# A change to a kernel

A Trainium2 kernel in raw Bass. Each change is traced through the code before it is run; then its result is given, and at the end why.

## The inputs

From the reference program:

~~~python
D_MODEL = 2048
BATCH = 1
SEQ = 256
DEPTH = 1
N_HEADS = 16
Q_LORA_RANK = 512
KV_LORA_RANK = 512
QK_NOPE_DIM = 128
QK_ROPE_DIM = 64
V_HEAD_DIM = 128
ROPE_THETA = 10000.0
ATTN_WIDTH = N_HEADS * V_HEAD_DIM
Q_BLOCK = 128
POOL_WIDTH = D_MODEL // 2
POOL_WINDOWS = (2, 4, 8, 16)
POOL_GROUPS = len(POOL_WINDOWS)
POOL_GROUP_DIM = POOL_WIDTH // POOL_GROUPS
N_MEM = 256
MEM_HEADS = 4
MEM_HEAD_DIM = D_MODEL // MEM_HEADS
D_FF = 5632
CONV_WIDTH = 3
EPS = 1e-6
IN_SIZES = (Q_LORA_RANK, KV_LORA_RANK, QK_ROPE_DIM, POOL_WIDTH, D_MODEL, D_MODEL)
D_IN = Q_LORA_RANK + KV_LORA_RANK + QK_ROPE_DIM + POOL_WIDTH + 2 * D_MODEL
kernel_name = "hybrid_mla_pool_memxattn_convffn"
_drawn_inputs = setup_inputs
def setup_inputs(seed: int = 0) -> dict:
    key = jax.random.key(seed)
    ks = iter(jax.random.split(key, 40))
    L = DEPTH
    def w(shape, fan_in):
        return jax.random.normal(next(ks), shape, jnp.float32) * fan_in ** -0.5
    def gain(shape):
        return 1.0 + 0.05 * jax.random.normal(next(ks), shape, jnp.float32)
    x = jax.random.normal(next(ks), (BATCH, SEQ, D_MODEL), jnp.float32)
    mem = jax.random.normal(next(ks), (BATCH, N_MEM, D_MODEL), jnp.float32)
    offset = jax.random.randint(next(ks), (BATCH, 1), 0, 4096, jnp.int32)
    positions = (offset + jnp.arange(SEQ, dtype=jnp.int32)[None, :]).astype(jnp.int32)
    return {
        "x": x,
        "mem": mem,
        "positions": positions,
        "g_mix_pre": gain((L, D_MODEL)),
        "w_in": w((L, D_MODEL, D_IN), D_MODEL),
        "g_q_a": gain((L, Q_LORA_RANK)),
        "w_q_b": w((L, Q_LORA_RANK, N_HEADS * (QK_NOPE_DIM + QK_ROPE_DIM)), Q_LORA_RANK),
        "g_kv_a": gain((L, KV_LORA_RANK)),
        "w_kv_b": w((L, KV_LORA_RANK, N_HEADS * (QK_NOPE_DIM + V_HEAD_DIM)), KV_LORA_RANK),
        "w_attn_br": w((L, ATTN_WIDTH, D_MODEL), ATTN_WIDTH),
        "w_pool_grp": w((L, POOL_GROUPS, POOL_GROUP_DIM, POOL_GROUP_DIM), POOL_GROUP_DIM),
        "pool_scale": gain((L, POOL_WIDTH)),
        "w_pool_br": w((L, POOL_WIDTH, D_MODEL), POOL_WIDTH),
        "w_mix_out": w((L, D_MODEL, D_MODEL), D_MODEL),
        "g_mix_post": gain((L, D_MODEL)),
        "g_mem_pre": gain((L, D_MODEL)),
        "g_mem_kv": gain((L, D_MODEL)),
        "w_mem_q": w((L, D_MODEL, D_MODEL), D_MODEL),
        "w_mem_kv": w((L, D_MODEL, 2 * D_MODEL), D_MODEL),
        "w_mem_o": w((L, D_MODEL, D_MODEL), D_MODEL),
        "g_mem_post": gain((L, D_MODEL)),
        "g_ffn_pre": gain((L, D_MODEL)),
        "w_ffn_in": w((L, D_MODEL, 2 * D_FF), D_MODEL),
        "conv_w": w((L, CONV_WIDTH, 2 * D_FF), CONV_WIDTH),
        "conv_b": 0.01 * jax.random.normal(next(ks), (L, 2 * D_FF), jnp.float32),
        "w_ffn_out": w((L, D_FF, D_MODEL), D_FF),
        "g_ffn_post": gain((L, D_MODEL)),
    }
def setup_inputs(seed=0):
    import zlib
    import numpy as np
    out = dict(_drawn_inputs(seed))
    spreads = {}
    factors = {'g_q_a': 7.245, 'g_kv_a': 4.976, 'conv_b': 7.934, 'pool_scale': 7.794}
    for name, (base, spread) in spreads.items():
        noise = np.random.default_rng([zlib.crc32(name.encode()), seed]).standard_normal(out[name].shape)
        drawn = base * np.exp(spread * noise) if base else spread * noise
        out[name] = __import__('jax').numpy.asarray(drawn.astype(out[name].dtype))
    for name, factor in factors.items():
        out[name] = (out[name] * factor).astype(out[name].dtype)
    return out
~~~

## The kernel

This version passes the check below. Parts that the changes do not touch are left out, as marked.

~~~python
from contextlib import ExitStack
import numpy as np
import concourse.bass as bass
from concourse import mybir
ALU = mybir.AluOpType
ACT = mybir.ActivationFunctionType
AX = mybir.AxisListType
F32 = mybir.dt.float32
F32R = mybir.dt.float32r
I32 = mybir.dt.int32
P = 128
NEG = -1.0e30
# ... lines 13 to 15 left out
RAW_SLOTS = 4
AHEAD = 4
CHUNK_IN = 64
WARM_UP = 12
# ... lines 20 to 23 left out
def hybrid_layer(nc, a, out, x3_spill):
    S, D = a["x"].shape[1:]
    TT = S // P
    KD = D // P
# ... lines 28 to 36 left out
    NC = 512
# ... lines 38 to 44 left out
    MSCALE = float(MHD ** -0.5)
    V_LAT = 0
# ... lines 47 to 56 left out
    V_FIN = V_MO + ND * 8
# ... lines 58 to 84 left out
    T_X, T_Q, T_C, T_D, T_Y, T_O = 0, 8, 10, 12, 16, 20
# ... lines 86 to 111 left out
    def sb_two(scope, name, shape):
        with nc.sbuf_tensor(name + "_words", shape, F32R) as words:
            pass
        return sb(scope, name, shape), words
    def sem(name):
        return ctx.enter_context(nc.semaphore(name))
    raw = sb(ctx, "raw", [P, RAW_SLOTS, 2, 2 * NC])
    whi = sb(ctx, "whi", [P, AHEAD, 2 * NC], F32R)
    wlo = sb(ctx, "wlo", [P, AHEAD, 2 * NC], F32R)
    ident = sb(ctx, "ident", [P, P])
    gmix = sb(ctx, "gmix", [P, KD])
# ... lines 123 to 131 left out
    actA = sb(life_a, "actA", [P, 2, KD, S], F32R)
    mixmem = ExitStack()
    actB = sb(mixmem, "actB", [P, 2, KD, S], F32R)
    bufX, bufX_words = sb_two(mixmem, "bufX", [P, TT, D])
# ... lines 136 to 225 left out
                     for t in (asum, asum_words))
    ones = cu[:, 0, 0:P]
    rdiag = cu[:, 1, :].rearrange("p (t s) -> p t s", t=TT)
    k_half = [gp_sb[:, b, :].rearrange("p (h s) -> p h s", h=2) for b in range(TT)]
    mq_sb = kch[:, :, :]
    mk_hi, mk_lo = (t[:, :].rearrange("p (d s) -> p d s", s=S) for t in (kvh, kvl))
    mv_hi, mv_lo = (t[:, :].rearrange("p (b n) -> p b n", n=NC) for t in (kvh, kvl))
    psum = ctx.enter_context(nc.psum_tensor("bank", [P, 8, 512], F32))
    bank = [psum[:, i, :] for i in range(8)]
    acc = bank[0:2]
    tr = bank[2:4]
    sc = bank[4:6]
    at = bank[6:8]
    four = bank[2:4] + bank[6:8]
# ... lines 240 to 246 stand in the diff
    t_filled, t_hi, t_out = sem("t_filled"), sem("t_hi"), sem("t_out")
    at_filled, at_out = sem("at_filled"), sem("at_out")
    x_in = [sem(f"x_in{q}") for q in range(ND)]
    gm_in, g_in, c_in, pos_in = sem("gm_in"), sem("g_in"), sem("c_in"), sem("pos_in")
    ident_ok, consts_ok, pm_ok, pm_step = sem("ident_ok"), sem("consts_ok"), sem("pm_ok"), sem("pm_step")
    part_zero = sem("part_zero")
    sq_done, sum_done, var_done, std_done, rstd_done = (sem(n) for n in (
        "sq_done", "sum_done", "var_done", "std_done", "rstd_done"))
    rope_step, trig_ok, abs_ok, rope_ok, ang_ok = (sem(n) for n in (
        "rope_step", "trig_ok", "abs_ok", "rope_ok", "ang_ok"))
    z_ok, q_filled, q_copied_out, q_sum, k_filled, k_copied_out, k_sum = (sem(n) for n in (
        "z_ok", "q_filled", "q_copied_out", "q_sum", "k_filled", "k_copied_out", "k_sum"))
    s_filled, s_max, s_nmax, s_exp, s_rsum, s_norm = (sem(n) for n in (
        "s_filled", "s_max", "s_nmax", "s_exp", "s_rsum", "s_norm"))
    mp_ok, kpe_zero, kpe_copied = sem("mp_ok"), sem("kpe_zero"), sem("kpe_copied")
    mrg_mul, mrg_ok = sem("mrg_mul"), sem("mrg_ok")
    mem_ok, keys_filled, keys_copied, keys_sum = (sem(n) for n in (
        "mem_ok", "keys_filled", "keys_copied", "keys_sum"))
    mem_in, x_again, gpost_in = sem("mem_in"), sem("x_again"), sem("gpost_in")
    y_gained, res_done = sem("y_gained"), sem("res_done")
    m_filled, m_max, m_nmax, m_exp, m_rsum, m_norm = (sem(n) for n in (
        "m_filled", "m_max", "m_nmax", "m_exp", "m_rsum", "m_norm"))
    mpT_filled, mpT_hi, mpT_out = sem("mpT_filled"), sem("mpT_hi"), sem("mpT_out")
    mq_hi, kv_hi, kv_lo = sem("mq_hi"), sem("kv_hi"), sem("kv_lo")
    spill, x3_in, stored = sem("spill"), sem("x3_in"), sem("stored")
    ga_filled, conv_step, gconv, uconv, gelu_ok, f_mul, f_hi, f_lo = (sem(n) for n in (
        "ga_filled", "conv_step", "gconv", "uconv", "gelu_ok", "f_mul", "f_hi", "f_lo"))
    half_out, sum_step, rdiag_ok, r_filled, r_out = (sem(n) for n in (
        "half_out", "sum_step", "rdiag_ok", "r_filled", "r_out"))
    b_loaded = [sem(f"b_loaded{h}") for h in range(2 * RAW_SLOTS)]
    f_added, xs_step, xs_full, xs_hi, xs_lo, q_copied, y_step = (sem(n) for n in (
# ... lines 278 to 284 left out
    def filled(f):
        return f + 1 if isinstance(f, int) and f < T_Y else f + 1 - 4
# ... lines 287 to 292 left out
    def f32(ap):
        return ap.bitcast(F32)
    def kpe_halves(v):
        both = whi[:, v % AHEAD, 0:8 * ROPE].rearrange("p (k n) -> p k n", n=2 * ROPE)
        src = raw[:, (v // 2) % RAW_SLOTS, v % 2, 0:4 * ROPE].rearrange("p (k n) -> p k n", n=ROPE)
# ... lines 298 to 322 left out
        elif u[2] in BRINGS:
# ... lines 324 to 344 left out
        def load(c, cs, src, n, kts=4):
# ... lines 346 to 445 left out
    def _(pool):
# ... lines 447 to 463 left out
        for g, w in enumerate(WINDOWS):
            for pm, queries in ((pm0, S), (pm1, P)):
# ... lines 466 to 473 left out
                pool.tensor_tensor(pm[:, g, 0:P], pm[:, g, 0:P], ident[:, :], ALU.subtract).then_inc(pm_ok, 1)
# ... lines 475 to 481 left out
        with pool.Fori(0, ND) as i:
            for t in range(TT):
                pool.wait_ge(acc_out[t], U_ATT + 4 * i + 3)
                ya = bufY[:, t, bass.ds(i * NC, NC)]
                pool.tensor_tensor(ya, ya, gp_sb[:, t, :], ALU.mult).then_inc(mp_ok, 1)
        def post(n, y, gain, k, cols=ND):
            pool.wait_ge(gpost_in, 16 * (k + 1))
            for j in range(cols):
                for t in range(TT):
                    pool.wait_ge(sq_done, SQ[n] + 2 * j + t + 1)
                    ya = y[:, t, j * NC:(j + 1) * NC]
                    pool.tensor_tensor(ya, ya, gain[:, j * NC:(j + 1) * NC], ALU.mult).then_inc(y_gained, 1)
# ... lines 494 to 497 left out
    def _(pe):
        def half(t, vs, lhs, kts, n, u, first, last, to=acc):
            s = vs % AHEAD
            if first and to[t] is acc[t] and not (isinstance(u, int) and u == 0):
                pe.wait_ge(acc_out[t], u)
            for kk, k in enumerate(kts):
                hi, lo = lhs(0, k)[:, t * P:(t + 1) * P], lhs(1, k)[:, t * P:(t + 1) * P]
                wh, wl = whi[:, s, kk * n:(kk + 1) * n], wlo[:, s, kk * n:(kk + 1) * n]
                f, l = first and kk == 0, last and kk == len(kts) - 1
                pe.matmul(to[t][:, 0:n], hi, wh, start=f, stop=False)
                pe.matmul(to[t][:, 0:n], hi, wl, start=False, stop=False)
                mm = pe.matmul(to[t][:, 0:n], lo, wh, start=False, stop=l)
            return mm
        def unit(v, vs, lhs, kts, n, u, first, last, to=acc):
            pe.wait_ge(lo_done, v + 1)
            mm = half(0, vs, lhs, kts, n, u, first, last, to)
            if last:
                mm.then_inc(acc0_ready, 1)
            half(1, vs, lhs, kts, n, u, first, last, to).then_inc(w_used, 1)
        def lhsA(part_, k):
            return actA[:, part_, k, :]
        def lhsB(part_, k):
            return actB[:, part_, k, :]
        def t_wait(f):
            if not (isinstance(f, int) and f < 2):
                pe.wait_ge(t_out, f - 1)
        def turn(dst, words):
            return pe.transpose(dst.bitcast(F32R), words, ident_r[:, :])
        def t_fill(f, fs, src, k, banks=tr):
            if banks is tr:
                t_wait(f)
            elif fs >= 4:
                pe.wait_ge(t_out, f - 3)
            for j in range(2):
                for t in range(TT):
                    o = j * S + t * P
                    mm = turn(banks[fs % len(banks)][:, o:o + P], src[:, t, (k + j) * P:(k + j + 1) * P])
            mm.then_inc(t_filled, 1)
        def at_wait(f):
            if not (isinstance(f, int) and f < 2):
                pe.wait_ge(at_out, f - 1)
        pe.wait_ge(ident_ok, 1)
        def keep_warm(times):
            for _ in range(times):
                pe.transpose(sc[0][:, 0:P], ident[:, :], ident[:, :])
        keep_warm(WARM_UP)
        pe.wait_ge(gm_in, 16)
        pe.transpose(sc[1][:, 0:KD], gmrow[:, :], ident[0:KD, 0:KD]).then_inc(at_filled, 1)
        pe.wait_ge(ident_ok, 2)
        def x_fill(k):
            if k == 0:
                pe.wait_ge(x_first, 16)
            elif k == 1 or k % 2 == 0:
# ... lines 551 to 571 stand in the diff
        mm.then_inc(w_used, 1)
        x_fill(2)
        x_fill(3)
        pe.wait_ge(hi_done, V_LAT + 2)
        pe.wait_ge(t_out, T_X + 2)
        for part_ in range(2):
            for t in range(TT):
                products(acc[t], t, V_LAT + 1, lhsA, (2, 3), part_, whi)
        pe.wait_ge(lo_done, V_LAT + 2)
        for t in range(TT):
            mm = products(acc[t], t, V_LAT + 1, lhsA, (2, 3), 0, wlo)
        mm.then_inc(w_used, 1)
        for v in range(16):
            if 1 < v < 8:
                pe.wait_ge(t_out, T_X + v + 1)
            if v > 1:
                unit(V_LAT + v, v, lhsA, (2 * (v % 8), 2 * (v % 8) + 1), NC, U_LAT + v // 8, v % 8 == 0, v % 8 == 7)
            if 0 < v < 5:
                x_fill(v + 3)
# ... lines 591 to 599 left out
        for v in range(16):
            unit(V_POOLIN + v, v, lhsA, (2 * (v % 8), 2 * (v % 8) + 1), NC, U_POOLIN + v // 8, v % 8 == 0, v % 8 == 7)
# ... lines 602 to 604 left out
        def pooled(f):
# ... lines 606 to 612 left out
            mm.then_inc(t_filled, 1)
        pe.wait_ge(pm_ok, 8)
        def kpe_unit(v):
# ... lines 616 to 619 left out
            for kk in range(4):
                both = whi[:, s, kk * 2 * ROPE:(kk + 1) * 2 * ROPE]
                for h in range(2):
                    mm = pe.matmul(acc[0][:, 0:S], both, actA[:, h, 4 * v + kk, :],
                                   start=(v == 0 and kk == 0 and h == 0), stop=(v == 3 and kk == 3 and h == 1))
# ... lines 625 to 641 left out
        for g in range(4):
            pe.wait_ge(lo_done, V_GRP + g + 1)
            pe.wait_ge(t_out, T_D + g + 1)
# ... lines 645 to 659 left out
        with pe.Fori(0, ND // 2) as i:
            for m in range(2):
                for k in range(4):
                    if m == 0:
                        pe.wait_ge(t_out, T_Y + k + 1)
# ... lines 665 to 687 left out
        def pair_job(i, m, k):
# ... lines 689 to 713 left out
            if k == 4:
# ... lines 715 to 723 left out
                mm.then_inc(t_filled, 1)
        with pe.Fori(0, NQ) as i:
            v, u = V_ATT + 24 * i, U_ATT + 4 * i
            for k in range(24):
                if k < 2:
                    if k == 0:
                        pe.wait_ge(t_out, T_O + 2 * i)
# ... lines 731 to 759 left out
        def ya_column(n, job):
            for k in range(8):
                if isinstance(n, int) and n == 0 and k == 6:
                    pe.wait_ge(t_out, T_O + 8)
                unit(V_YA + 8 * n + k, k, lhs_o, (2 * k, 2 * k + 1), NC, U_YA + n, k == 0, k == 7)
                job(k)
        pe.wait_ge(t_out, T_O + 7)
# ... lines 767 to 769 left out
        for k in range(8):
            if k < 6 and k % 2 == 0:
                pe.wait_ge(t_out, T_MRG + k + 2)
            if k == 6:
                pe.wait_ge(t_out, T_MRG + 8)
# ... lines 775 to 807 left out
        pe.wait_ge(t_out, T_MEM + 8)
# ... lines 809 to 817 left out
        def mem_head(n):
            def job(k):
# ... lines 820 to 846 left out
                if k in (5, 6):
# ... lines 848 to 858 left out
                    mm.then_inc(t_filled, 1)
            return job
        pe.wait_ge(t_out, T_X2 + 8)
# ... lines 862 to 864 left out
        pe.wait_ge(t_out, T_MOUT + 6)
        for k in range(8):
            if k == 6:
                mem_head(ND - 1)(6)
            if k >= 6:
                pe.wait_ge(t_out, T_MOUT + k + 1)
# ... lines 871 to 875 left out
        def x3_fill(f):
            j, t = X3_ORDER[f]
            pe.wait_ge(res_done, x3_at(j, t))
            if f >= 4:
                pe.wait_ge(t_out, T_X3 + f - 3)
            for i in range(4):
                mm = turn(four[f % 4][:, i * P:(i + 1) * P], bufX_words[:, t, (4 * j + i) * P:(4 * j + i + 1) * P])
            mm.then_inc(t_filled, 1)
# ... lines 884 to 921 left out
        def ffn_turn(i, first):
            for k in range(4 if first else 0, 16):
                v, kts = V_FIN + k, (2 * k, 2 * k + 1)
                if first and k == 4:
                    pe.wait_ge(t_out, T_X3 + 6)
                    pe.wait_ge(hi_done, v + 1)
# ... lines 928 to 934 left out
                elif first and k == 6:
                    pe.wait_ge(t_hi, 2 * (T_X3 + 7) + 2)
# ... lines 937 to 940 left out
                    pe.wait_ge(t_out, T_X3 + 8)
# ... lines 942 to 958 left out
        for t in range(TT):
            for k in range(4):
                f, v, kts = T_X3 + 2 * t + k // 2, V_FIN + k, (2 * k, 2 * k + 1)
                if (t, k) == (1, 0):
                    pe.wait_ge(t_hi, 2 * f + 2)
                    products(gate[1], 1, v, lhsA, kts, 0, whi, True)
                    products(gate[1], 1, v, lhsA, kts, 0, wlo)
                    pe.wait_ge(t_out, f + 1)
                    mm = products(gate[1], 1, v, lhsA, kts, 1, whi)
                elif (t, k) == (0, 3):
                    pe.wait_ge(hi_done, v + 1)
# ... lines 970 to 973 left out
                else:
                    if k % 2 == 0:
                        pe.wait_ge(t_out, f + 1)
# ... lines 977 to 995 left out
        def plain(n, t, opens, closes):
            p, kp, c = FOUT[n]
            dst = bank[((B11, B12), (B21, B22))[t][c]]
            for kk in range(2):
                hi, lo = (gT[:, h, 2 * kp + kk, t * P:(t + 1) * P] for h in range(2))
                mm = split3(dst, hi, lo, V_FOUT + n, kk, opens and kk == 0, closes and kk == 1)
            return mm
        def formed(n, opens, closes):
            p, g, f = FOUT[n]
            dst = bank[{"w11": Q1, "w21": B11, "w22": B12, "f7": B21, "f4": Q5, "f6": Q6, "f5": Q7}[f]]
            for kk in range(2):
                if f == "w11":
                    hi, lo = (gT[:, h, 4 * g + kk, 0:P] for h in range(2))
                elif f == "w21":
                    hi, lo = (gT[:, h, 4 * g + 2 + kk, 0:P] for h in range(2))
                elif f == "f7":
                    hi, lo = (gT[:, h, 4 * g + 2 + kk, P:S] for h in range(2))
                else:
                    x = XS[{"f4": 0, "f6": 1, "f5": 2, "w22": 3}[f]]
                    hi, lo = (x[:, h, 2 * g + kk, :] for h in range(2))
                mm = split3(dst, hi, lo, V_FOUT + n, kk, opens and kk == 0, closes and kk == 1)
# ... lines 1017 to 1023 left out
        def fout(p, to):
# ... lines 1025 to 1027 left out
            for n in range(START[p], to):
# ... lines 1029 to 1046 left out
                else:
                    for t, b in enumerate(banks_of(n)):
# ... lines 1049 to 1051 left out
        pe.wait_ge(gconv, 2 * NF)
        fout(0, START[1])
        fout(1, NU - 4)
        for n in range(NU - 4, NU):
            pe.wait_ge(lo_done, V_FOUT + n + 1)
            mm = plain(n, 0, False, n == NU - 1)
        mm.then_inc(acc0_ready, 1)
        for n in range(NU - 4, NU):
            mm = plain(n, 1, False, n == NU - 1)
        mm.then_inc(w_used, 4)
    @block.scalar
    def _(act):
        def hi(v, vs):
            if isinstance(v, int) and v >= N_UNITS:
# ... lines 1066 to 1073 stand in the diff
                act.wait_ge(w_used, v - AHEAD + 1)
            if isinstance(v, int) and V_KPE <= v < V_GRP:
                his, _, src = kpe_halves(v)
                act.activation(his, src, ACT.Copy).then_inc(hi_done, 1)
                return
            w = width(v)
            act.activation(whi[:, vs % AHEAD, 0:w], raw[:, c, vs % 2, 0:w], ACT.Copy).then_inc(hi_done, 1)
        def hi_at(base, i, per, k):
            ks = base + k + AHEAD
            c = (ks // 2) % RAW_SLOTS
            if isinstance(i, int):
                v = ks + per * i
                if v < N_UNITS:
                    hi(v, v)
# ... lines 1088 to 1091 left out
            act.activation(whi[:, ks % AHEAD, 0:w], raw[:, c, ks % 2, 0:w], ACT.Copy).then_inc(hi_done, 1)
        def evac(u, v, dst, n=None, width=NC, func=ACT.Copy, src=acc):
            if n is not None:
                act.wait_ge(rstd_done, normed(n))
            for t in range(TT):
# ... lines 1097 to 1100 left out
                scale = 1.0 if n is None else rstd[:, n, t:t + 1]
                act.activation(dst[t], src[t][:, 0:width], func, scale=scale).then_inc(acc_out[t], 1)
        def square(n, k, src, dst=None, squares=sc[0][:, :]):
# ... lines 1104 to 1111 left out
        def square_of(n, t):
            act.wait_ge(sq_done, SQ[n] + 6 + t)
            act.activation(sc[0][:, :], acc[t][:, :], ACT.Square,
# ... lines 1115 to 1118 left out
        def t_split(f, fs, dst, scale=None, ready=None, banks=tr, gains=gcol):
            if ready is None:
                act.wait_ge(t_filled, filled(f))
            else:
                act.wait_ge(w_used, ready)
            for j in range(2):
                act.activation(dst[j], banks[fs % len(banks)][:, j * S:(j + 1) * S], ACT.Copy,
                               scale=1.0 if scale is None else gains[:, scale + j:scale + j + 1]).then_inc(t_hi, 1)
        def at_copy(f, fs, dst, width=512, parts=P):
            act.wait_ge(at_filled, f + 1)
            act.activation(dst, at[fs % 2][0:parts, 0:width], ACT.Copy).then_inc(at_out, 1)
        act.dma_start(gmrow[:, :], a["g_mix_pre"][0].rearrange("(k p) -> k p", p=P)).then_inc(gm_in, 16)
        act.wait_ge(ident_ok, 1)
        act.activation(ident_r[:, :], ident[:, :], ACT.Copy).then_inc(ident_ok, 1)
        act.wait_ge(at_filled, 1)
        act.activation(gmix[:, :], sc[1][:, 0:KD], ACT.Copy).then_inc(at_out, 1)
# ... lines 1135 to 1142 stand in the diff
        act.wait_ge(part_zero, 1)
        for k in range(16):
            if k < 4:
                x_split(k + 4)
            if k in (6, 15):
                evac(U_LAT + k // 8, V_LAT + 8 * (k // 8) + 7, [zlat[:, k // 8, t, :] for t in range(TT)], N_X)
            if k == 5:
                root(N_X)
            hi_at(V_LAT, 0, 16, k)
            if k == 0:
                act.wait_ge(x_first, 16)
            if k < 4:
                act.wait_ge(x_in[k], 16)
                for t in range(TT):
# ... lines 1157 to 1182 left out
        for k in range(8):
            if k == 3:
                act.wait_ge(w_used, V_KPE + 4)
                act.activation(kpe_raw[:, :], acc[0][:, 0:S], ACT.Copy).then_inc(kpe_copied, 1)
            if k >= 4:
                g = k - 4
                t_split(T_Y + g, g, [actB[:, 0, KP + 2 * g + j, :] for j in range(2)], G_POOL + 2 * g,
                        V_GRP + g + 1, banks=four)
            if k == 4:
                act.wait_ge(acc0_ready, U_KPE + 1)
                for t in range(TT):
                    act.activation(kpe_two[:, t, :], acc[1][:, t * P:(t + 1) * P], ACT.Copy,
                                   scale=rstd[:, N_X, t:t + 1]).then_inc(acc_out[t], 1)
# ... lines 1196 to 1207 left out
        def heads_out(first_filled, nth, v, dst, copied):
            for b in range(2):
# ... lines 1210 to 1213 left out
                act.activation(dst[b], psum[:, 2 + 2 * b:4 + 2 * b, 0:S], ACT.Copy).then_inc(copied, 1)
# ... lines 1215 to 1263 left out
        def branch_out(u, n, v, dst, y):
            for t in range(TT):
# ... lines 1266 to 1269 left out
                act.activation(dst[t], acc[t][:, :], ACT.Copy).then_inc(acc_out[t], 1)
# ... lines 1271 to 1276 left out
        def column(base, u, n, dst, norm, job, y=None, ahead=()):
# ... lines 1278 to 1292 left out
        act.wait_ge(t_out, T_O + 8)
# ... lines 1294 to 1322 left out
        def keys_column(n, job):
            first = FIRST[1 - n % 2]
            for k in range(8):
                if k == 7:
                    for b in range(2):
# ... lines 1328 to 1331 left out
                        act.activation(memk[:, 4 * n + 2 * b:4 * n + 2 * b + 2, :],
                                       psum[:, first[b]:first[b] + 2, 0:S], ACT.Copy).then_inc(keys_copied, 1)
# ... lines 1334 to 1345 left out
        def mem_head(n):
            def job(k):
                if k == 0:
                    for b in range(2):
                        act.wait_ge(at_filled, A_MQ + 2 * n + b + 1)
                        act.activation(mqr[:, 0, 2 * b:2 * b + 2, :].rearrange("p k s -> p (k s)"),
                                       at[(A_MQ + b) % 2][:, :], ACT.Copy).then_inc(mq_hi, 1)
                if k == 2:
                    act.wait_ge(m_nmax, n + 1)
                    for t in range(TT):
                        act.activation(mp_sb[:, t, :], sc[0][:, t * S:(t + 1) * S], ACT.Exp, bias=mnmax[:, t:t + 1],
                                       scale=MSCALE, accum_out=msum[:, t:t + 1]).then_inc(m_exp, 1)
                if k == 4:
                    act.wait_ge(mpT_filled, n + 1)
                    act.activation(mpr[:, 0, :, :], sc[1][:, :].rearrange("p (b s) -> p b s", b=2),
                                   ACT.Copy).then_inc(mpT_hi, 1)
                if k == 3:
                    act.activation(mv_hi, memv[:, :, bass.ds(n * NC, NC)], ACT.Copy).then_inc(kv_hi, 1)
# ... lines 1364 to 1366 left out
                if k == 7 and not (isinstance(n, int) and n == ND - 1):
                    act.activation(mk_hi, memk[:, bass.ds(4 * n + 4, 4), :], ACT.Copy).then_inc(kv_hi, 1)
            return job
        def first_keys(k):
            if k == 7:
                act.wait_ge(keys_sum, 2 * ND)
                act.activation(mk_hi, memk[:, 0:4, :], ACT.Copy).then_inc(kv_hi, 1)
# ... lines 1374 to 1388 left out
        def x3_split(f):
            j, t = X3_ORDER[f]
            act.wait_ge(t_filled, filled(T_X3 + f))
            for i in range(4):
                op = act.activation(actA[:, 0, 4 * j + i, t * P:(t + 1) * P], four[f % 4][:, i * P:(i + 1) * P],
                                    ACT.Copy, scale=gcol[:, G_FFN + 4 * j + i:G_FFN + 4 * j + i + 1])
                if i % 2 == 1:
                    op.then_inc(t_hi, 1)
# ... lines 1397 to 1425 left out
        def up_hi(i, b):
            act.wait_ge(f_mul, 2 * i + b + 1)
            act.activation(gT[:, 0, bass.ds(4 * i + 2 * b, 2), :], cu[:, 2 * b:2 * b + 2, :],
                           ACT.Copy).then_inc(f_hi, 1)
        def ffn_turn(i, first):
            for k in range(16):
# ... lines 1432 to 1436 left out
                elif k % 8 == 7:
# ... lines 1438 to 1441 left out
                    for b in range(2):
                        act.activation(asum[:, m, 2 * b:2 * b + 2, :],
                                       psum[:, FIRST[m][b]:FIRST[m][b] + 2, 0:S], ACT.Copy).then_inc(half_out, 1)
# ... lines 1445 to 1447 left out
                if first and k == 9:
                    act.wait_ge(r_filled, 1)
                    act.activation(rtok[:, :], acc[0][:, 0:S], ACT.Copy).then_inc(r_out, 1)
# ... lines 1451 to 1468 left out
        def f_hi_of(n):
# ... lines 1470 to 1475 left out
            act.activation(whi[:, n % AHEAD, :], form_at(u), ACT.Copy).then_inc(hi_done, 1)
        def xs_split(f, j0, j1, nth):
            act.wait_ge(xs_full, nth)
            act.activation(XS[f][:, 0, j0:j1, :], XF[f][:, 1, j0:j1, :], ACT.Copy).then_inc(xs_hi, 1)
# ... lines 1480 to 1484 left out
        def q_copy(p):
            act.wait_ge(w_used, V_FOUT + FORM_END[p] + 1)
            act.activation(y3[:, 0, 2 * p * NC:(2 * p + 1) * NC], bank[Q1], ACT.Copy).then_inc(q_copied, 1)
# ... lines 1488 to 1519 left out
    def _(dve):
        def lo(v, vs):
            c, w = (vs // 2) % RAW_SLOTS, width(vs)
            dve.wait_ge(hi_done, v + 1)
            if isinstance(v, int) and V_KPE <= v < V_GRP:
                his, los, src = kpe_halves(v)
                dve.tensor_tensor(los, src, f32(his), ALU.subtract).then_inc(lo_done, 1)
                return
            dve.tensor_tensor(wlo[:, vs % AHEAD, 0:w], raw[:, c, vs % 2, 0:w], f32(whi[:, vs % AHEAD, 0:w]),
                              ALU.subtract).then_inc(lo_done, 1)
# ... lines 1530 to 1534 left out
        def t_split(f, fs, hi_, lo_, scale=None, banks=tr, gains=gcol):
            dve.wait_ge(t_hi, 2 * f + 2)
# ... lines 1537 to 1543 left out
            op.then_inc(t_out, 1)
        def tiles(buf, k):
            return [[buf[:, h, k + j, :] for j in range(2)] for h in range(2)]
        def norm(n, parts, width=D):
# ... lines 1548 to 1550 left out
            dve.tensor_scalar(var[:, n, :], ssq[:, n, :], 1.0 / width, EPS, ALU.mult, ALU.add).then_inc(var_done, 1)
            dve.wait_ge(std_done, normed(n))
            dve.reciprocal(rstd[:, n, :], std[:, n, :]).then_inc(rstd_done, 1)
        def latent_norm(n, j):
            dve.wait_ge(rstd_done, normed(n))
            for t in range(TT):
                dve.tensor_scalar(zlat[:, j, t, :], zlat[:, j, t, :], rstd[:, n, t:t + 1], None,
                                  ALU.mult).then_inc(z_ok, 1)
        def variance_of(n, t):
            o = slice(t, t + 1)
# ... lines 1561 to 1563 left out
            dve.tensor_scalar(var[:, n, o], ssq[:, n, o], 1.0 / D, EPS, ALU.mult, ALU.add).then_inc(var_done, 1)
        def rstd_of(n, t):
            o = slice(t, t + 1)
# ... lines 1567 to 1569 left out
        def last_gain(t, y, gain):
            o = slice((ND - 1) * NC, ND * NC)
            dve.tensor_tensor(y[:, t, o], acc[t][:, :], gain[:, o], ALU.mult).then_inc(acc_out[t], 1)
# ... lines 1573 to 1577 left out
        def rotate(xs, ys, first_step, rotations):
            if not isinstance(rotations, int):
                dve.wait_ge(rope_ok, rotations)
            for h, x in enumerate(xs):
                x1, x2 = x[:, :, 0:HALF], x[:, :, HALF:ROPE]
                y1, y2 = ys[h][:, :, 0:HALF], ys[h][:, :, HALF:ROPE]
                dve.tensor_tensor(y1, x1, cosT[:, :, :], ALU.mult)
                dve.tensor_tensor(rope_part(h, 0), x2, sinT[:, :, :], ALU.mult)
                dve.tensor_tensor(y2, x2, cosT[:, :, :], ALU.mult)
                last = dve.tensor_tensor(rope_part(h, 1), x1, sinT[:, :, :], ALU.mult)
            last.then_inc(rope_step, 1)
            dve.wait_ge(rope_step, first_step + 1)
            for h, y in enumerate(ys):
                y1, y2 = y[:, :, 0:HALF], y[:, :, HALF:ROPE]
                dve.tensor_tensor(y1, y1, rope_part(h, 0), ALU.subtract)
                last = dve.tensor_tensor(y2, y2, rope_part(h, 1), ALU.add)
            last.then_inc(rope_ok, 1)
        def rope_part(h, j):
            return ropet[:, j, h * TT * HALF:(h + 1) * TT * HALF].rearrange("p (t c) -> p t c", t=TT)
        dve.memset(part[:, :, :, :], 0.0).then_inc(part_zero, 1)
# ... lines 1598 to 1604 stand in the diff
            lo(k, k)
        for k in range(16):
            if k < 4:
                x_split(k + 4)
            if k == 5:
                norm(N_X, 8)
            lo_at(V_LAT, 0, 16, k)
            if k == 14:
                dve.wait_ge(pos_in, 16)
                dve.wait_ge(consts_ok, 1)
                step(dve.tensor_copy(posf[:, :], pos_i[:, :]))
                for t in range(TT):
                    step(dve.tensor_scalar(ang[:, t, :], invf[:, :], posf[:, t:t + 1], None, ALU.mult))
                step(dve.tensor_scalar(turns[:, :, :], ang[:, :, :], float(1 / (2 * np.pi)), ROUND, ALU.mult, ALU.add))
                step(dve.tensor_scalar(turns[:, :, :], turns[:, :, :], ROUND, None, ALU.subtract))
                for c in (TWO_PI_A, TWO_PI_B, TWO_PI_C):
                    step(dve.scalar_tensor_tensor(out=ang[:, :, :], in0=turns[:, :, :], scalar=-c,
                                                  in1=ang[:, :, :], op0=ALU.mult, op1=ALU.add))
                step(dve.tensor_scalar(ang[:, :, :], ang[:, :, :], 3.1415925, -3.1415925, ALU.min, ALU.max))
                step(dve.scalar_tensor_tensor(out=turns[:, :, :], in0=ang[:, :, :], scalar=-1.0, in1=ang[:, :, :],
                                              op0=ALU.mult, op1=ALU.min))
# ... lines 1626 to 1640 left out
        for k in range(8):
            if k >= 4:
                t_split(T_Y + k - 4, k - 4, *tiles(actB, KP + 2 * (k - 4)), G_POOL + 2 * (k - 4), four)
# ... lines 1644 to 1658 left out
        def row_max(n, h):
# ... lines 1660 to 1666 left out
            dve.tensor_scalar(nmax[:, h, :], smax[:, h, :], -SCALE, None, ALU.mult).then_inc(s_nmax, 1)
        def normalise(n, h):
# ... lines 1669 to 1671 left out
            for t in range(TT):
                o = slice(t * P, (2 * t + 1) * P)
                dve.tensor_scalar(prob[:, h, o], prob[:, h, o], rsum[:, h, t:t + 1], None,
                                  ALU.mult).then_inc(s_norm, 1)
# ... lines 1676 to 1718 left out
        def merge(n):
            def job(k):
                if k == 0:
                    for t in range(TT):
# ... lines 1723 to 1725 left out
                        dve.tensor_tensor(y, y, g, ALU.mult).then_inc(mrg_mul, 1)
# ... lines 1727 to 1735 left out
        def mem_split(k):
# ... lines 1737 to 1740 left out
            if k < 4:
                for t in range(TT):
                    o = memv[:, t, k * NC:(k + 1) * NC]
                    dve.tensor_scalar(o, o, rstd[:, N_MEM, t:t + 1], None, ALU.mult).then_inc(mem_ok, 1)
# ... lines 1745 to 1749 left out
        def residual(n, q, y, x, dst, gained):
            t, o = q % 2, slice(q // 2 * NC, (q // 2 + 1) * NC)
            dve.wait_ge(y_gained, gained + q + 1)
            dve.scalar_tensor_tensor(out=dst[:, t, o], in0=y[:, t, o], scalar=rstd[:, n, t:t + 1], in1=x[:, t, o],
                                     op0=ALU.mult, op1=ALU.add).then_inc(res_done, 1)
# ... lines 1755 to 1783 left out
        def mem_head(n):
            def job(k):
                if k == 0:
                    for b in range(2):
                        dve.wait_ge(mq_hi, 2 * n + b + 1)
                        hi_, lo_ = (mqr[:, h, 2 * b:2 * b + 2, :].rearrange("p k s -> p (k s)") for h in range(2))
                        dve.tensor_tensor(lo_, at[(A_MQ + b) % 2][:, :], f32(hi_), ALU.subtract).then_inc(at_out, 1)
                if k == 1:
# ... lines 1792 to 1795 left out
                    dve.tensor_scalar(mnmax[:, :], mmax[:, :], -MSCALE, None, ALU.mult).then_inc(m_nmax, 1)
                if k == 3:
# ... lines 1798 to 1800 left out
                    for t in range(TT):
                        dve.tensor_scalar(mp_sb[:, t, :], mp_sb[:, t, :], mrsum[:, t:t + 1], None,
                                          ALU.mult).then_inc(m_norm, 1)
                if k == 4:
                    dve.wait_ge(kv_hi, 2 * n + 2)
                    dve.tensor_tensor(mv_lo, memv[:, :, bass.ds(n * NC, NC)], f32(mv_hi),
                                      ALU.subtract).then_inc(kv_lo, 1)
                    dve.wait_ge(mpT_hi, n + 1)
                    dve.tensor_tensor(mpr[:, 1, :, :], sc[1][:, :].rearrange("p (b s) -> p b s", b=2),
                                      f32(mpr[:, 0, :, :]), ALU.subtract).then_inc(mpT_out, 1)
                if k in (5, 6):
                    t_split(T_MOUT + 2 * n + k - 5, k - 5, *tiles(actB, 4 * n + 2 * (k - 5)))
                if k == 7 and not (isinstance(n, int) and n == ND - 1):
                    dve.wait_ge(kv_hi, 2 * n + 3)
                    dve.tensor_tensor(mk_lo, memk[:, bass.ds(4 * n + 4, 4), :], f32(mk_hi),
                                      ALU.subtract).then_inc(kv_lo, 1)
            return job
        def first_keys(k):
            if k == 7:
                dve.wait_ge(kv_hi, 1)
                dve.tensor_tensor(mk_lo, memk[:, 0:4, :], f32(mk_hi), ALU.subtract).then_inc(kv_lo, 1)
# ... lines 1822 to 1833 left out
        def x3_residual(j, t):
# ... lines 1835 to 1839 left out
            dve.scalar_tensor_tensor(out=bufX[:, t, o], in0=bufY[:, t, o], scalar=rstd[:, N_Y2, t:t + 1],
                                     in1=bufX[:, t, o], op0=ALU.mult, op1=ALU.add).then_inc(res_done, 1)
        def x3_split(f):
            j, t = X3_ORDER[f]
            dve.wait_ge(t_hi, 2 * (T_X3 + f) + 2)
# ... lines 1845 to 1849 left out
            op.then_inc(t_out, 1)
# ... lines 1851 to 1875 left out
        def conv(src, dst, col, first_step, done):
            tile = [(src[j], dst[:, j, :],
                     [ccol[:, c, bass.ds(col + j, 1)] for c in range(4)]) for j in range(2)]
            for x, y, w in tile:
                dve.tensor_scalar(y, x, w[2], w[3], ALU.mult, ALU.add).then_inc(conv_step, 1)
            for j, (x, y, w) in enumerate(tile):
                dve.wait_ge(conv_step, first_step + j + 1)
                dve.scalar_tensor_tensor(out=y[:, 1:S], in0=x[:, 0:S - 1], scalar=w[1], in1=y[:, 1:S],
                                         op0=ALU.mult, op1=ALU.add).then_inc(conv_step, 1)
# ... lines 1885 to 1889 left out
        def halves(i, m, b):
# ... lines 1891 to 1895 left out
            dve.tensor_tensor(a, a, rtok[:, :].unsqueeze(1).broadcast_to([P, 2, S]), ALU.mult).then_inc(sum_step, 1)
# ... lines 1897 to 1899 left out
        def up_conv(i, b):
# ... lines 1901 to 1904 left out
            dve.tensor_tensor(u, u, cg[:, 2 * b:2 * b + 2, :], ALU.mult).then_inc(f_mul, 1)
        def up_lo(i, b):
            dve.wait_ge(f_hi, 2 * i + b + 1)
            g = [gT[:, h, bass.ds(4 * i + 2 * b, 2), :] for h in range(2)]
            dve.tensor_tensor(g[1], cu[:, 2 * b:2 * b + 2, :], f32(g[0]), ALU.subtract).then_inc(f_lo, 1)
# ... lines 1910 to 1953 left out
        def f_lo_of(n):
            dve.wait_ge(hi_done, V_FOUT + n + 1)
            dve.tensor_tensor(wlo[:, n % AHEAD, :], form_at(FOUT[n]), f32(whi[:, n % AHEAD, :]),
                              ALU.subtract).then_inc(lo_done, 1)
# ... lines 1958 to 1971 left out
        def xs_make(i0, i1, n, batch):
# ... lines 1973 to 1978 left out
            if n == 0:
                dve.wait_ge(w_used, V_FOUT)
                dve.tensor_tensor(s_(0, 1), x(0, 0, 1), x(0, 1, 1), ALU.subtract)
                dve.tensor_tensor(s_(0, 0), x(1, 0, 1), x(1, 1, 1), ALU.subtract).then_inc(xs_step, 1)
            elif n == 1:
                dve.tensor_tensor(s_(2, 1), x(0, 0, 0), x(0, 0, 1), ALU.subtract)
                dve.tensor_tensor(s_(2, 0), x(1, 0, 0), x(1, 0, 1), ALU.subtract).then_inc(xs_step, 1)
# ... lines 1986 to 1990 left out
            elif n == 3:
                dve.wait_ge(xs_full, 4 * batch + 1)
                dve.tensor_tensor(s_(1, 1), s_(0, 1), x(0, 0, 0), ALU.subtract).then_inc(xs_step, 1)
            elif n == 4:
                dve.wait_ge(xs_step, done + 3)
                dve.tensor_tensor(s_(1, 1), s_(1, 1), x(1, 0, 0), ALU.subtract).then_inc(xs_full, 1)
# ... lines 1997 to 2002 left out
            else:
# ... lines 2004 to 2006 left out
                dve.tensor_tensor(xs[:, 1], XF[f][:, 1, 2 * i0:2 * i1, :], f32(xs[:, 0]), ALU.subtract).then_inc(xs_lo, 1)
# ... lines 2008 to 2068 left out
        def out_gain(t):
            o = slice((ND - 1) * NC, ND * NC)
            dve.wait_ge(y_step, 8 + 7 + t)
            dve.tensor_tensor(bank[(B12, B22)[t]], y3[:, t, o], gpost3[:, o], ALU.mult).then_inc(acc_out[t], 1)
        def out_residual(j, t):
# ... lines 2074 to 2078 left out
            dve.scalar_tensor_tensor(out=y3[:, t, o], in0=bank[(B12, B22)[t]], scalar=rstd[:, N_Y3, t:t + 1],
                                     in1=x3[:, t, o], op0=ALU.mult, op1=ALU.add).then_inc(res_done, 1)
# ... lines 2081 to 2106 left out
~~~

## The check

Each version is built for the chip and then run in the instruction-level simulator with its race detector on. The run must end, and the outputs must be finite and agree with the reference within bounds. A version can fail by a data race, a semaphore race, a deadlock, NaN or inf, wrong values, a read of memory that it has not written, or a refusal by the build. The simulator fills memory that was never written with NaN and refuses most reads of bytes that still belong to an earlier tile. The race detector takes semaphore waits and drains, with what follows from them, as order. Queue order serves between TensorE's matmuls and transposes, except in the row-tile case below; on another engine it does not order a compute instruction's write after an earlier compute instruction's read, whatever the distance. It also counts as data races, when nothing orders them, two engines on one PSUM bank and 32-partition quadrant, reads included; two matmuls from different row tiles of one tiling mode into one bank and quadrant; and two Pool instructions in which different Q7 cores both read or both write the same 16 partitions, the cores being counted from each operand's start partition. A wait on an engine's compute instruction covers its earlier compute instructions. Most reads of SBUF or PSUM bytes last written under another tensor's name are refused, padding included.

## Change 1, to the kernel above

~~~diff
--- before.py
+++ after.py
@@ -240,7 +240,8 @@
     gate = (acc[0], sc[1])
     FIRST = ((0, 4), (2, 6))
     w_loaded = [sem(f"w_loaded{s}") for s in range(RAW_SLOTS)]
-    w_first, w_third, x_first = sem("w_first"), sem("w_third"), sem("x_first")
+    w_first, w_third, x_first, hi_half, x_lo0 = (sem(n) for n in (
+        "w_first", "w_third", "x_first", "hi_half", "x_lo0"))
     hi_done, lo_done, w_used = sem("hi_done"), sem("lo_done"), sem("w_used")
     acc0_ready = sem("acc0_ready")
     acc_out = [sem("acc0_out"), sem("acc1_out")]
@@ -551,21 +552,27 @@
                 pe.wait_ge(x_in[k // 2], 16)
             t_fill(T_X + k, k, bufX_words, 2 * k, four)
         x_fill(0)
-        keep_warm(WARM_UP)
-        def products(dst, t, v, lhs, kts, part_, weights, first=False):
+        keep_warm(WARM_UP - 5)
+        def products(dst, t, v, lhs, kts, part_, weights, first=False, half_of=(0, 1)):
             s = v % AHEAD
-            for kk, k in enumerate(kts):
+            for kk in half_of:
+                k = kts[kk]
                 mm = pe.matmul(dst[:, :], lhs(part_, k)[:, t * P:(t + 1) * P],
                                weights[:, s, kk * NC:(kk + 1) * NC], start=first and kk == 0, stop=False)
             return mm
-        pe.wait_ge(hi_done, 1)
-        pe.wait_ge(t_hi, 2)
-        products(acc[0], 0, V_LAT, lhsA, (0, 1), 0, whi, True)
-        x_fill(1)
-        products(acc[1], 1, V_LAT, lhsA, (0, 1), 0, whi, True)
-        pe.wait_ge(t_out, T_X + 1)
-        for t in range(TT):
-            products(acc[t], t, V_LAT, lhsA, (0, 1), 1, whi)
+        for kk in range(2):
+            if kk == 0:
+                pe.wait_ge(hi_half, 1)
+                pe.wait_ge(t_hi, 1)
+            else:
+                x_fill(1)
+                pe.wait_ge(hi_done, 1)
+                pe.wait_ge(t_hi, 2)
+            for t in range(TT):
+                products(acc[t], t, V_LAT, lhsA, (0, 1), 0, whi, True, (kk,))
+            pe.wait_ge((x_lo0, t_out)[kk], 1)
+            for t in range(TT):
+                products(acc[t], t, V_LAT, lhsA, (0, 1), 1, whi, False, (kk,))
         pe.wait_ge(lo_done, 1)
         for t in range(TT):
             mm = products(acc[t], t, V_LAT, lhsA, (0, 1), 0, wlo)
@@ -1066,8 +1073,8 @@
                 return
             c = (vs // 2) % RAW_SLOTS
             turn = v // 8 if isinstance(v, int) else None
-            if turn == 0 and v in (0, 2):
-                act.wait_ge(w_first if v == 0 else w_third, 16)
+            if turn == 0 and v == 2:
+                act.wait_ge(w_third, 16)
             else:
                 act.wait_ge(w_loaded[c], CHUNK_IN * (turn + 1))
             if v >= AHEAD:
@@ -1135,8 +1142,14 @@
         act.wait_ge(at_out, 1)
         def x_split(k):
             t_split(T_X + k, k, [actA[:, 0, 2 * k + j, :] for j in range(2)], 2 * k, banks=four, gains=gmix)
-        x_split(0)
-        hi(0, 0)
+        act.wait_ge(t_filled, filled(T_X))
+        for j in range(2):
+            act.activation(actA[:, 0, j, :], four[0][:, j * S:(j + 1) * S], ACT.Copy,
+                           scale=gmix[:, j:j + 1]).then_inc(t_hi, 1)
+            if j == 0:
+                act.wait_ge(w_first, 16)
+            o = slice(j * NC, (j + 1) * NC)
+            act.activation(whi[:, 0, o], raw[:, 0, 0, o], ACT.Copy).then_inc((hi_half, hi_done)[j], 1)
         for k in range(1, 4):
             x_split(k)
             hi(k, k)
@@ -1598,7 +1611,12 @@
         dve.wait_ge(at_out, 1)
         def x_split(k):
             t_split(T_X + k, k, *tiles(actA, 2 * k), 2 * k, four, gmix)
-        x_split(0)
+        for j in range(2):
+            dve.wait_ge(t_hi, j + 1)
+            op = dve.scalar_tensor_tensor(out=actA[:, 1, j, :], in0=four[0][:, j * S:(j + 1) * S],
+                                          scalar=gmix[:, j:j + 1], in1=f32(actA[:, 0, j, :]),
+                                          op0=ALU.mult, op1=ALU.subtract)
+            op.then_inc((x_lo0, t_out)[j], 1)
         lo(0, 0)
         for k in range(1, 4):
             x_split(k)
~~~

### Trace

1. The diff, hunk by hunk.
- Hunk 1: adds the semaphores `hi_half` and `x_lo0`.
- Hunk 2 (PE): `keep_warm(WARM_UP - 5)`; `products` gains `half_of`; the first unit runs per `kk`, with waits on `hi_half`, `t_hi`, `hi_done`, `x_lo0` and `t_out`. It touches `acc[0]`, `acc[1]` (banks 0, 1), `actA[:, 0/1, 0/1, :]` and `whi[:, 0, :]`, and moves `x_fill(1)`.
- Hunk 3 (ACT `hi`): the `w_first` wait for v == 0 goes; `w_third` stays for v == 2.
- Hunk 4 (ACT): `x_split(0)` and `hi(0, 0)` are interleaved by hand. They read `four[0]` and `raw[:, 0, 0, :]`, write `actA[:, 0, j, :]` and halves of `whi[:, 0]`, and increment `t_hi`, `hi_half` and `hi_done`.
- Hunk 5 (DVE): `x_split(0)` becomes two `scalar_tensor_tensor` ops, each behind `t_hi >= j + 1`. They read `four[0]`, write `actA[:, 1, j, :]`, and increment `x_lo0` and `t_out`.

2. Geometry. S = 256, TT = 2, NC = 512, T_X = 0, V_LAT = 0. `four = bank[2:4] + bank[6:8]`, so `four[0]` is bank 2 and `four[1]` is bank 3. `t_fill(0, 0, ...)` writes offsets `o = j * S + t * P` = 0, 128, 256, 384 of bank 2 on all 128 partitions, then `mm.then_inc(t_filled, 1)`. Column half j = 0 is 0:256 and half j = 1 is 256:512. Both lie in one 2 KiB bank and cover all four quadrants.

3. The ACT stream after the change, behind `act.wait_ge(t_filled, filled(T_X))` with `filled(0) = 1`:
- A0: reads `four[0][:, 0:256]`, writes `actA[:, 0, 0, :]`, `t_hi` becomes 1.
- `act.wait_ge(w_first, 16)`.
- W0: `whi[:, 0, 0:512]` from `raw[:, 0, 0, 0:512]`, `hi_half` becomes 1.
- A1: reads `four[0][:, 256:512]`, writes `actA[:, 0, 1, :]`, `t_hi` becomes 2.
- W1: `whi[:, 0, 512:1024]`, `hi_done` becomes 1.
Both bank reads follow the PE fill through `t_filled`. After this block `t_hi` = 2 and `hi_done` = 1, as after the old `x_split(0)` and `hi(0, 0)`, so `2 * f + 2` and `v + 1` in later waits keep their meaning.

4. The DVE stream after the change:
- `dve.wait_ge(t_hi, 1)`, then D0: `in0=four[0][:, 0:256]`, `in1=actA[:, 0, 0, :]`, writes `actA[:, 1, 0, :]`, `x_lo0` becomes 1.
- `dve.wait_ge(t_hi, 2)`, then D1: reads `four[0][:, 256:512]`, `t_out` becomes 1.
The old path opened with `dve.wait_ge(t_hi, 2 * f + 2)`, which is `t_hi >= 2` for f = 0, before any DVE read of bank 2. That wait leaves with the removed `x_split(0)`, and D0 now waits for 1 only.

5. Are D0 and A1, both reading bank 2, ordered? D0 waits on `t_hi >= 1`, which places it after A0 and says nothing of A1, a later ACT instruction. A1 is preceded by the waits on `t_filled >= 1`, `at_out >= 1` (the ACT's own `gmix` copy) and `w_first >= 16` (a DMA count). `t_filled = 1` comes from the PE fill that precedes A0 and so D0. None of these follows from D0. The only increment of D0 is `x_lo0`, and the only wait on it is `pe.wait_ge((x_lo0, t_out)[kk], 1)` on PE. No ACT wait stands between W0 and A1 that PE or DVE could satisfy after D0. The ACT block is printed whole, from `act.wait_ge(t_filled, ...)` to W1, so no omitted line sits inside it. The Trainium skill, page "PSUM — Partial Sum Buffer", states that two different engines on one bank and quadrant collide even when both read and even at disjoint columns, and that colliding readers mostly get wrong data. The check counts this pair as a data race, reads included. D0 (VectorE, columns 0:256) and A1 (ScalarE, columns 256:512) are such a pair: a bank conflict on bank 2 with no order in either direction.

6. The rest of bank 2. A0 against D0 is ordered by `t_hi >= 1`. A1 against D1 is ordered by `t_hi >= 2`. The next PE write to bank 2 is `x_fill(4)`, where `fs >= 4` gives `pe.wait_ge(t_out, f - 3)` = `t_out >= 1`. That is D1's increment, which covers D0 as an earlier DVE instruction and A1 through `t_hi >= 2`. Only the pair of step 5 stays open.

7. PE accumulation flags. For kk = 0, `products(..., True, (0,))` gives `start=first and kk == 0` true once for bank 0 and once for bank 1. The lo products have `first=False`. For kk = 1, `first` is True but `kk == 0` fails, so they add. Each bank gets one opening matmul, then hi·whi and lo·whi for both k and, after `lo_done >= 1`, hi·wlo for both k: the same six products per bank as before.

8. PE operand reads. kk = 0 hi reads `actA[:, 0, 0]` behind `t_hi >= 1` and `whi[:, 0, 0:512]` behind `hi_half >= 1`. kk = 0 lo reads `actA[:, 1, 0]` behind `x_lo0 >= 1`. kk = 1 hi reads `actA[:, 0, 1]` behind `t_hi >= 2` and `whi[:, 0, 512:1024]` behind `hi_done >= 1`. kk = 1 lo reads `actA[:, 1, 1]` behind `t_out >= 1`. Each read follows a write under the same tensor name. W1 writes columns disjoint from those the kk = 0 matmuls read. `x_fill(1)` writes bank 3, which has no earlier reader in this phase.

9. Weights and the removed wait. `hi(0, 0)` is no longer called, so the dropped `w_first` branch is replaced by the explicit wait before W0, which also stands before W1. Whether the `w_first` transfer and `width(0)` span all 1024 columns is set in lines left out; the PE reads `kk * NC` up to 1024 for this unit. `lo(0, 0)` waits `hi_done >= 1`, which W1 raises, and a wait on W1 covers W0.

10. Semaphores and deadlock. `hi_half` and `x_lo0` each have one increment and one wait for 1. `t_hi >= 1` is first met by A0, since only ACT raises it, each time on completion, and the wait for 1 names the first of them. Progress: the PE fill gives `t_filled`, A0 and W0 give `t_hi` and `hi_half`, D0 gives `x_lo0`, and PE issues `x_fill(1)` before waiting on `hi_done`, which needs nothing further from PE. The chain completes. Two more semaphores add little; the total cannot be formed from the printed lines.

11. Operand legality. D0 and D1 take one PSUM tensor input, one SBUF input and an SBUF pointer scalar, all starting at partition 0, and write SBUF. That meets the limit of one PSUM tensor input per VectorE instruction. `keep_warm(7)` writes bank 4 from PE only.

12. Weighing. Flags, counts, operand ordering and progress all close on printed waits. The one open place is step 5: lowering the DVE wait from `t_hi >= 2` to `t_hi >= 1` leaves D0 unordered against A1 on bank 2. The missing order is structural, holds on every schedule and comes at the very start of the run. The forecast is a data race, reported as a PSUM bank conflict between VectorE and ScalarE.

Verdict before the run: it fails with a data race (chance of passing: 5 in 100).

### Result

The version failed with a data race.

~~~text
PsumBankConflict: PSUM bank conflict (core 0): DVE READ(bank) and the earlier Activation READ(bank) both use PSUM bank 2, partitions 0-31, and nothing orders them: the earlier instruction is Activation instruction #6 and engine DVE is only synchronized with Activation instructions through #4.
Prior Instruction I-6521 : ACT Activation out=[dt.float32r@actA_set+256:[[8192, 128], [1, 256]]] in=[dt.float32@bank_set+1280:[[4096, 128], [1, 256]], 0, dt.float32@gmix_set+1:[[16, 128], [1, 1]], 0] func=ActivationFunctionType.Copy  update:S[t_hi]++1
Current Instruction I-8777 : DVE TensorScalarPtr wait:S[t_hi]>=1 out=[dt.float32r@actA_set+4096:[[8192, 128], [1, 256]]] in=[dt.float32@bank_set+1024:[[4096, 128], [1, 256]], dt.float32@gmix_set:[[16, 128], [1, 1]], dt.float32@actA_set:[[8192, 128], [1, 256]]] op0=AluOpType.mult reverse0=False op1=AluOpType.subtract reverse1=False apply_transpose=False is_tensor_scalar_addr=False is_scalar_tensor_tensor=True is_tensor_tensor_scan=False negate_second_output=False  update:S[x_lo0]++1
~~~

## Trying a fix

Step 5 found this fault. The current DVE read at offset 1024 is its D0, behind `S[t_hi]>=1`; the prior Activation read #6 at 1280 is its A1. Both use bank 2. A repair can order them; an ACT wait on `x_lo0` before A1 does so and keeps D0 early.

~~~diff
--- before.py
+++ after.py
@@ -1145,4 +1145,6 @@
         act.wait_ge(t_filled, filled(T_X))
         for j in range(2):
+            if j == 1:
+                act.wait_ge(x_lo0, 1)
             act.activation(actA[:, 0, j, :], four[0][:, j * S:(j + 1) * S], ACT.Copy,
                            scale=gmix[:, j:j + 1]).then_inc(t_hi, 1)
~~~

A1 now starts after D0 completes, and D1 still follows A1 through `t_hi >= 2`, so the four reads of bank 2 alternate in order. D0 needs only A0, which precedes the new wait, so no cycle arises; W0 also stands before it. `x_lo0` keeps its single increment, and no count changes. What remains is a second fault behind the first, perhaps in a left-out line that uses `w_first` or `hi_done`; the printed waits show none. Chance of passing: 91 in 100.

The patched version passed the check.

The run confirms that the patched version passes the check; it was not run on a chip. The patch cures the fault: A1 starts only after D0, and D0 still starts on `t_hi >= 1`. It gives up the overlap of D0 with A1, and holds W1 behind D0 too. Raising the wait before D0 to `t_hi >= 2` would also order the pair, but would take back D0's early start.

## Why change 1 failed

The rule comes from the Trainium skill, page "PSUM — Partial Sum Buffer": two engines on one bank and quadrant collide, reads and disjoint columns included. In the passing kernel `dve.wait_ge(t_hi, 2 * f + 2)` held VectorE until both ScalarE reads had finished.

A chip would be harmed when the two reads overlap: the page reports error 1004 and mostly wrong data for colliding readers; not run on a chip.

The trace in hindsight. Step 5 decided it, and it holds. Step 4 found the lost `t_hi >= 2` wait. Step 9 rested on left-out lines for the span of the `w_first` transfer and `width(0)`, and step 10 could not total the semaphores. The patched version keeps the weight copies, the `w_first` wait and both new semaphores, and its pass settles both doubts for the check. The trace named no second fault, and the run showed none.

To carry over. When a wait on a PSUM reader is split to per-half counts so that VectorE starts earlier, check whether the halves share a bank: any two accesses of one bank and quadrant by different engines need an order, two reads at disjoint columns included.
